# A change to a kernel

A Trainium2 kernel in raw Bass. Each change is traced through the code before it is run; then its result is given, and at the end why.

## The inputs

From the reference program:

~~~python
D_MODEL = 1024
BATCH = 1
SEQ = 256
DEPTH = 4
GRID_W = 64
CTX_LEN = 256
N_MIXERS = 3
N_A = (DEPTH + 2) // 3
N_B = (DEPTH + 1) // 3
N_C = DEPTH // 3
D_FF = 2816
FFN_CONV = 3
A_HEADS = 16
A_KV_HEADS = 4
A_HEAD_DIM = 64
A_WINDOW = 128
A_BLOCK = 128
ROPE_BASE = 10000.0
B_HEADS = 8
B_HEAD_DIM = 128
B_CONV = 3
B_CHUNK = 64
C_HEADS = 4
C_KEY_DIM = 128
C_VAL_DIM = 256
C_GATE_RANK = 16
C_GATE_TAU = 16.0
C_CHUNK = 64
NORM_EPS = 1e-5
DN_ALPHA = (2 * DEPTH) ** 0.25
DN_BETA = (8 * DEPTH) ** -0.25
kernel_name = 'hybrid_interleaved_swa_gdn_gla_prefix_dit'
~~~

The reference program's inputs, by name, type and shape:

~~~text
x: float32 [1, 256, 1024]
c: float32 [1, 1024]
ctx: float32 [1, 256, 1024]
c_ctx: float32 [1024]
ada_w: float32 [4, 1024, 6144]
ada_b: float32 [4, 6144]
ln_g: float32 [4, 2, 1024]
ln_b: float32 [4, 2, 1024]
ffn_w_up: float32 [4, 1024, 5632]
ffn_conv_w: float32 [4, 3, 2816]
ffn_conv_b: float32 [4, 2816]
ffn_w_down: float32 [4, 2816, 1024]
attn_w_qkv: float32 [2, 1024, 1536]
attn_sink: float32 [2, 16]
attn_w_o: float32 [2, 1024, 1024]
gdn_w_in: float32 [1, 1024, 4128]
gdn_conv_w: float32 [1, 3, 3072]
gdn_a_log: float32 [1, 2, 8]
gdn_dt_bias: float32 [1, 2, 8]
gdn_norm_w: float32 [1, 128]
gdn_w_o: float32 [1, 1024, 1024]
gla_w_in: float32 [1, 1024, 3104]
gla_w_gate2: float32 [1, 2, 16, 512]
gla_gate_b: float32 [1, 2, 512]
gla_norm_w: float32 [1, 256]
gla_w_o: float32 [1, 1024, 1024]
~~~

## The kernel

This version passes the check below. Parts that the changes do not touch are left out, as marked.

~~~python
from contextlib import ExitStack, contextmanager
import numpy as np
import concourse.bass as bass
from concourse import mybir
ALU = mybir.AluOpType
ACT = mybir.ActivationFunctionType
AX = mybir.AxisListType
F32 = mybir.dt.float32
F32R = mybir.dt.float32r
U8 = mybir.dt.uint8
P = 128
D = 1024
KT = D // P
CTX = 256
SEQ = 256
TOK = CTX + SEQ
TT = TOK // P
DEPTH = 4
LAYERS = 4
D_FF = 2816
FT = D_FF // P
EPS = 1e-5
ALPHA = (2 * DEPTH) ** 0.25
# ... lines 24 to 31 stand in the diff
A_Q = A_HEADS * A_HD
A_SCALE = A_HD ** -0.5
# ... lines 34 to 44 left out
CONVW = lambda l, tap: 3 * P + (l * 3 + tap) * FT
CONVB = lambda l: 3 * P + DEPTH * 3 * FT + l * FT
CVEC = 3 * P + DEPTH * 4 * FT
# ... lines 48 to 50 left out
ROWT = 7
ROWS = (96, 96, 128, 128, 128, 112, 75)
STAT = ((4, 5), (0, 1))
K_ID, K_ONE, K_MEAN, K_TRI, K_TRIB, K_STR, K_STRB, K_ROT, K_AM = [P * i for i in range(9)]
# ... lines 55 to 61 stand in the diff
    c[:, K_ID:K_ID + P] = np.eye(P)
    c[:, K_ONE:K_ONE + P] = 1
    c[:, K_MEAN:K_MEAN + P] = 1.0 / D
# ... lines 65 to 81 left out
    c[:, K_COS:K_COS + SEQ] = np.cos(ang).T[i % half]
    c[:, K_SIN:K_SIN + SEQ] = np.sin(ang).T[i % half]
# ... lines 84 to 89 stand in the diff
        m[:, n], m[:, NL + n] = up, up.T
    m[:, 2 * NL] = np.eye(P)
    return c, m.reshape(P, -1)
class Engine:
    def __init__(self, eng, own, gate):
        self.eng, self.own, self.gate = eng, own, gate
        self.at, self.turn = {}, None
    def skip(self, sem, n=1):
        k = sem.name
        self.at[k] = self.at.get(k, 0) + n
    def next(self, sem, n=1):
        self.skip(sem, n)
        v = self.at[sem.name]
        return v if self.turn is None else v + self.turn[0] * self.turn[1][sem.name]
    def step(self):
        self.skip(self.own)
        return 1
    def count(self):
        return self.next(self.own, 0)
    def stand(self):
        if self.turn is not None:
            self.eng.sem_inc(self.gate, 1)
    @contextmanager
    def loop(self, n, per):
        per = {s.name: k for s, k in per.items()}
        before = dict(self.at)
# ... lines 116 to 123 left out
def build(nc, a, out):
    with ExitStack() as ctx:
        top = [nc.sbuf_base + (-nc.sbuf_base) % 64]
        def sb(name, shape, dt=F32, at=None):
            size = int(np.prod(shape[1:])) * (1 if dt == U8 else 4)
            if at is None:
                at = top[0]
                top[0] += (size + 63) // 64 * 64
            assert at + size <= nc.sbuf_usable_end, (name, at + size)
            return nc.alloc_sbuf_tensor_at(name, shape, dt, offset=at)
        sem = lambda n: ctx.enter_context(nc.semaphore(n))
        bank = [ctx.enter_context(nc.psum_tensor(f"bank{i}", [P, 512], F32)) for i in range(8)]
        con = sb("con", [P, K_N])
        msk = sb("msk", [P, 2 * NL + 1, P], U8)
        vec = sb("vec", [P, ROWT * P])
# ... lines 139 to 145 stand in the diff
        w_lo = sb("w_lo", [P, 4, PIECE], F32R)
        U0 = top[0]
# ... lines 148 to 150 left out
        ada_w = sb("ada_w", [P, 2, UNIT])
        ada_0 = sb("ada_0", [P, ADA_SLOTS, UNIT], at=U0)
# ... lines 153 to 159 stand in the diff
        warm = sb("warm", [P, 1])
        gdp = sb("gdp", [P, 2, 2 * B_HEADS])
# ... lines 162 to 165 left out
        xin = sb("xin", [P, TT, D], at=AR0)
        rows = sb("rows", [P, ROWT, P], at=AR0 + TT * D * 4)
        msk_f = sb("msk_f", [P, 2 * NL + 1, P], at=AR0 + (TT * D + ROWT * P) * 4)
        xout = sb("xout", [P, 2, D], at=AR0)
        g = sb("g", [P, FT, TOK], at=AR0)
        gs_hi = sb("gs_hi", [P, 4, TOK], F32R, at=AR0 + FT * K4)
        gs_lo = sb("gs_lo", [P, 4, TOK], F32R, at=AR0 + (FT + 4) * K4)
        cv = sb("cv", [P, 2, TOK], at=AR0 + (FT + 8) * K4)
# ... lines 174 to 195 left out
        bt = [[sb(f"b{n}{d}", [P, 4, P], at=U0 + (7 * d + i) * K4) for i, n in enumerate(("D", "E", "AT", "NL", "T", "TT", "A"))]
              for d in range(2)]
# ... lines 198 to 208 left out
        cS = sb("cS", [P, C_HEADS, C_VD], at=LN0)
        cF = sb("cF", [P, 2, TOK], at=LN0 + 2 * K4)
        cb = sb("cb", [P, 2, TOK], at=LN0 + 4 * K4)
        clow = sb("clow", [33, TOK], at=LN0)
        cw2 = sb("cw2", [33, 2 * C_K], at=LN0 + K4)
        clg = sb("clg", [P, 3, TOK], at=LN0 + 3 * K4)
        ctw = sb("ctw", [P, KT, C_TAIL], at=LN0 + 6 * K4)
        clt = sb("clt", [P, P], at=LN0 + 6 * K4 + 1024)
        cel = sb("cel", [P, C_HEADS, TT], at=LN0 + 6 * K4 + 1536)
# ... lines 218 to 220 left out
        w_split = sem("piece_split")
# ... lines 222 to 229 stand in the diff
        st_ready = sem("silu_c_ready")
# ... lines 231 to 241 left out
        u_ready = sem("u_ready")
# ... lines 243 to 314 left out
        own = {e: sem(f"{e}_step") for e in ("sp", "act", "pe", "dve", "pool")}
        gates = {e: sem(f"{e}_turn") for e in ("sp", "act", "pe", "dve", "pool")}
# ... lines 317 to 334 left out
        toks = lambda l: slice(CTX if last(l) else 0, TOK)
        seqs = lambda l: (1,) if last(l) else (0, 1)
        half = lambda s: slice(s * CTX, s * CTX + 256)
        ident = con[:, K_ID:K_ID + P]
# ... lines 339 to 345 stand in the diff
            sp = Engine(eng, own["sp"], gates["sp"])
            unit = [0]
            def load(src, ks=KT):
                s = unit[0] % 2
                if unit[0] >= 2:
                    eng.wait_ge(w_split, sp.next(w_split, 4))
                    sp.stand()
                dst = w_raw[:, s, :].rearrange("p (k n) -> p k n", k=ks)
                eng.dma_start(dst, src).then_inc(w_loaded[s], 16)
# ... lines 355 to 362 stand in the diff
            for n, w in enumerate((a["gdn_a_log"], a["gdn_dt_bias"])):
# ... lines 364 to 373 left out
            for t, r0, src in small:
                eng.dma_start(rows[r0:r0 + src.shape[0], t, :], src).then_inc(s_con, 16)
            eng.dma_start(xin[:, 0:2, :], a["ctx"][0].rearrange("(t p) d -> p t d", p=P)).then_inc(s_in, 16)
            eng.dma_start(xin[:, 2:4, :], a["x"][0].rearrange("(t p) d -> p t d", p=P)).then_inc(s_in, 16)
# ... lines 378 to 384 stand in the diff
                    sp.skip(u_ready, 2 * KT)
                if KIND[l] == "attn":
                    for n in range(6):
                        load(column(a["attn_w_qkv"][slot], n * 256))
                    wo = a["attn_w_o"][slot]
                if l == 0:
                    eng.wait_ge(ada_done, sp.next(ada_done, ADA_SLOTS))
                    load_ada(ADA_FIRST)
                    load_ada(ADA_FIRST + 1)
                    for n in range(2):
                        load(column(wo, n * 256))
                    for n in range(ADA_FIRST + 2, ADA_UNITS):
                        load_ada(n)
                if KIND[l] == "gdn":
# ... lines 399 to 401 left out
                    eng.wait_ge(u_ready, sp.next(u_ready, KT))
# ... lines 403 to 407 left out
                if KIND[l] == "gla":
# ... lines 409 to 411 left out
                    eng.wait_ge(w2_zero, sp.next(w2_zero))
# ... lines 413 to 432 left out
            for t in range(2):
                eng.wait_ge(x_out, sp.next(x_out))
# ... lines 435 to 437 left out
        def _(eng):
            pool = Engine(eng, own["pool"], gates["pool"])
            unit = [0]
            def split(n=1):
                for _ in range(n):
# ... lines 443 to 445 left out
                    for q in range(4):
# ... lines 447 to 449 left out
                        src = w_raw[:, s, q * PIECE:(q + 1) * PIECE]
                        eng.tensor_scalar(w_hi[:, q, :], src, 1.0, 0.0, ALU.mult, ALU.add).then_inc(pool.own, pool.step())
                        eng.wait_ge(pool.own, pool.count())
                        pool.stand()
                        eng.tensor_tensor(w_lo[:, q, :], src, w_hi[:, q, :].bitcast(F32), ALU.subtract).then_inc(w_split, 1)
                    unit[0] += 1
            def new_x(l, w):
                for t in range(KT):
                    eng.wait_ge(uhi_ready, pool.next(uhi_ready))
                    T = toks(l)
                    eng.tensor_scalar(x[:, t, T], x[:, t, T], vec[:, LNG(l, w, t):LNG(l, w, t) + 1],
                                      vec[:, LNB(l, w, t):LNB(l, w, t) + 1], ALU.mult, ALU.add).then_inc(x_ready, 1)
# ... lines 462 to 482 left out
            def linear_attention():
                for d in range(2):
                    for n in range(C_HEADS * (NL + 2)):
                        h, v = divmod(n, NL + 2)
                        eng.wait_ge(f_ready, pool.next(f_ready))
                        if (d, n) == (0, 0):
                            eng.memset(cqf[:], 0.0).then_inc(pool.own, pool.step())
                            eng.memset(ckf[:], 0.0).then_inc(pool.own, pool.step())
                            eng.wait_ge(pool.own, pool.count())
# ... lines 492 to 529 left out
        def _(eng):
            act = Engine(eng, own["act"], gates["act"])
            def make_u(l_aff, w, l):
                S = toks(l)
# ... lines 534 to 546 left out
            def attention(l):
                slot, T = l // 3, toks(l)
                qts = range(T.start // P, TT)
                for n in range(5):
                    eng.wait_ge(w_done, act.next(w_done, 4))
                    for m in range(2):
                        b = bank[(n % 2) * 2 + m]
                        dst, S = (aq[:, 2 * n + m, T], T) if n < 4 else (ak[:, m, :], slice(0, TOK))
# ... lines 555 to 595 left out
            def delta_net():
                tail_hi()
                for n in range(13):
                    if n < 12:
# ... lines 600 to 606 left out
                        for m in range(2):
                            j = 2 * n + m
                            eng.wait_ge(conv_done, act.next(conv_done))
                            dst = (bq, bk, bo)[j // 8][:, j % 8, :]
# ... lines 611 to 615 left out
                    if 1 <= n <= 8:
                        for m in range(2):
                            eng.wait_ge(ss_ready, act.next(ss_ready))
                            eng.activation(brn[:, m, :], bank[4 + m][:], ACT.Sqrt, bias=con[:, K_COL + 1:K_COL + 2]).then_inc(rt_ready, 1)
                    if n < 8:
                        eng.wait_ge(act.own, act.count())
# ... lines 622 to 631 left out
                eng.wait_ge(act.own, act.count())
# ... lines 633 to 665 left out
            def linear_attention():
# ... lines 667 to 680 left out
                for i in range(8):
# ... lines 682 to 686 left out
                    eng.wait_ge(act.own, act.count())
                    eng.activation(r, r, ACT.Exp, scale=-1.0).then_inc(act.own, act.step())
                    eng.wait_ge(act.own, act.count())
                    eng.activation(r, r, ACT.Ln, bias=1.0).then_inc(l1_ready, 1)
                eng.wait_ge(la_ready, act.next(la_ready, 3))
                for d in range(2):
                    for n in range(C_HEADS * (NL + 2)):
                        h, v = divmod(n, NL + 2)
                        B, F = cb[:, h % 2, :], cF[:, n % 2, :]
                        if v == 0:
                            eng.wait_ge(cum_ready, act.next(cum_ready))
                            if (d, h) > (0, 1):
                                eng.wait_ge(act.own, act.count())
# ... lines 700 to 714 left out
            def head_finish(o, gate, heads, dim):
                for i in range(len(heads) + 2):
                    if 0 <= i - 1 < len(heads):
# ... lines 718 to 721 left out
                        eng.activation(sq[:, j % 2, :], bank[4 + j % 2][:], ACT.Sqrt, bias=con[:, K_COL + 2:K_COL + 3],
# ... lines 723 to 726 left out
                    if i - 2 >= 0:
                        for t in heads[i - 2]:
                            eng.wait_ge(og2_ready, act.next(og2_ready))
# ... lines 730 to 737 stand in the diff
                    eng.wait_ge(c_ready, act.next(c_ready))
# ... lines 739 to 741 left out
                act.skip(sq_used, 3)
                eng.wait_ge(act.own, act.count())
                eng.activation(warm[:], con[:, K_COL:K_COL + 1], ACT.Sqrt).then_inc(act.own, act.step())
# ... lines 745 to 751 stand in the diff
            for l in range(LAYERS):
                T = toks(l)
# ... lines 754 to 758 left out
                if KIND[l] == "gla":
                    act.skip(st_upd, 16)
                    linear_attention()
                    head_finish(co, cg, [(2 * h, 2 * h + 1) for h in range(C_HEADS)], C_VD)
# ... lines 763 to 781 stand in the diff
                    eng.wait_ge(w_done, act.next(w_done, 4))
                    act.stand()
                    for m in range(2):
                        f = i * 2 + m
                        eng.activation(cv[:, m, T], bank[m][:, T], ACT.Identity,
# ... lines 787 to 812 stand in the diff
                        act.stand()
                    eng.activation(gs_hi[:, slot, T], gf, ACT.Copy).then_inc(gs_h, 1)
                eng.wait_ge(g_done, act.next(g_done, 2))
                act.skip(g_done, -2)
                for f in range(4):
                    g_hi(f, g[:, f, T], False)
                with act.loop(4, {w_done: 8}) as i:
                    for j in range(4):
                        g_hi(j, g[:, bass.ds(i * 4 + 4 + j, 1), T].rearrange("p a n -> p (a n)"), True)
                for f in range(20, FT):
                    g_hi(f % 4, g[:, f, T], True)
                act.skip(w_done, 8)
# ... lines 825 to 829 left out
        def _(eng):
            pe = Engine(eng, own["pe"], gates["pe"])
            ada_n = [0]
# ... lines 833 to 855 left out
            def attention(l):
                slot, T = l // 3, toks(l)
                qts = range(T.start // P, TT)
                def rotate(t, src):
                    if t >= 2:
                        eng.wait_ge(rot_used, pe.next(rot_used))
                    eng.matmul(bank[4 + t % 2][:, 0:SEQ], con[:, K_ROT:K_ROT + P], src, start=True, stop=True).then_inc(rot_ready, 1)
                for n in range(5):
                    column_unit(u_hi, u_lo, (0, 1) if n % 2 == 0 else (2, 3), T if n < 4 else slice(0, TOK),
                                first=u_tile if n == 0 else None)
# ... lines 866 to 877 left out
                for i in range(len(items) + 3):
# ... lines 879 to 900 left out
                    if 0 <= i - 3:
# ... lines 902 to 908 left out
                        for kt in range(n):
                            mm = eng.matmul(bank[4 + t % 2][r:r + 64, qt * P:(qt + 1) * P], av[:, kt, h // 4 * 64:h // 4 * 64 + 64],
# ... lines 911 to 922 stand in the diff
            def tail_unit():
# ... lines 924 to 939 left out
            def linear_attention():
# ... lines 941 to 975 left out
                for d in range(2):
                    for n in range(C_HEADS * (NL + 2)):
# ... lines 978 to 985 left out
                        for t in range(TT):
                            tk = slice(t * P, (t + 1) * P)
                            dst = bank[n % 2][:, tk]
# ... lines 989 to 1019 left out
            def delta_net():
                for n in range(16 + 2):
# ... lines 1022 to 1027 left out
                    if 1 <= n <= 8:
                        for m in range(2):
# ... lines 1030 to 1032 left out
                            eng.matmul(bank[4 + m][:], ones, bsq[:, m, :], start=True, stop=True).then_inc(ss_ready, 1)
# ... lines 1034 to 1053 left out
                eng.matmul(bank[5][:, 64:128], ones, b_g[:].rearrange("p t h -> p (t h)"), start=True, stop=True).then_inc(gc_ready, 1)
                eng.wait_ge(sm_b, pe.next(sm_b, 2))
                mask_tri = (K_TRI, K_TRIB)
                for s in range(TT):
                    for hg in range(2):
# ... lines 1059 to 1118 left out
                        for d in range(2):
# ... lines 1120 to 1130 left out
                            for b in range(4):
                                mm = eng.matmul(bank[3 * d + 2][:, b * P:(b + 1) * P], NLm[:, b, :], Dm[:, b, :], start=True, stop=True)
# ... lines 1133 to 1158 stand in the diff
                mm = eng.matmul(bank[STAT[w][0]][:, S], meanw, x[:, t, S], start=(t == 0), stop=(t == KT - 1))
                if t == KT - 1:
                    mm.then_inc(mean_ready, 1)
            def variance_sums(l, w):
                S = toks(l)
# ... lines 1164 to 1168 left out
            def u_tile(k):
                if k not in seen:
                    seen.add(k)
                    eng.wait_ge(u_ready, pe.next(u_ready))
# ... lines 1173 to 1182 left out
                    mm = eng.transpose(bank[t][:, j * P:(j + 1) * P], xin[:, j, t * P:(t + 1) * P], ident)
                mm.then_inc(xt_done, 1)
# ... lines 1185 to 1191 stand in the diff
                if KIND[l] == "attn":
# ... lines 1193 to 1210 left out
                more = l + 1 < LAYERS
                if l == 0:
# ... lines 1213 to 1240 stand in the diff
                def down_unit(slots, start, stop):
                    for q in range(4):
                        eng.wait_ge(w_split, pe.next(w_split))
                        pe.stand()
                        if q % 2 == 0:
                            eng.wait_ge(gs_ready, pe.next(gs_ready))
                            pe.stand()
# ... lines 1248 to 1269 left out
        def _(eng):
            dve = Engine(eng, own["dve"], gates["dve"])
            def modulation(l, parts=range(6)):
                J = slice(parts[0] * KT, (parts[-1] + 1) * KT)
                b = vec[:, ADAB(l, J.start):ADAB(l, J.stop)].unsqueeze(2).to_broadcast([P, J.stop - J.start, 2])
                src = bank[6][:, 2 * J.start:2 * J.stop].rearrange("p (j s) -> p j s", s=2)
                eng.tensor_tensor(mod[:, l, J], src, b, ALU.add).then_inc(dve.own, dve.step())
                eng.wait_ge(dve.own, dve.count())
                part = lambda n: mod[:, l, n * KT:(n + 1) * KT, :]
                for w in range(2):
# ... lines 1280 to 1284 left out
                    eng.tensor_scalar(scale, part(3 * w + 1), 1.0, None, ALU.add).then_inc(dve.own, dve.step())
# ... lines 1286 to 1291 left out
                    eng.wait_ge(dve.own, dve.count())
                    eng.tensor_tensor(shift, scale, bias, ALU.mult).then_inc(dve.own, dve.step())
                    eng.wait_ge(dve.own, dve.count())
                    eng.tensor_tensor(shift, shift, part(3 * w), ALU.add).then_inc(dve.own, dve.step())
                    eng.tensor_tensor(scale, scale, gain, ALU.mult).then_inc(dve.own, dve.step())
                eng.wait_ge(dve.own, dve.count())
                eng.sem_inc(mod_ready, 1)
            def u_low(l, t):
                S = toks(l)
                eng.wait_ge(uhi_ready, dve.next(uhi_ready))
                eng.tensor_tensor(u_lo[:, t, S], u32[:, t % 2, S], u_hi[:, t, S].bitcast(F32), ALU.subtract).then_inc(u_ready, 1)
            def residual(l, w, t, b):
                for s in seqs(l):
                    ins = eng.scalar_tensor_tensor(x[:, t, half(s)], bank[b][:, half(s)], gat[:, l, w, t, s:s + 1],
# ... lines 1306 to 1332 stand in the diff
                cos, sin = con[:, K_COS:K_COS + SEQ], con[:, K_SIN:K_SIN + SEQ]
                for t in range(10):
# ... lines 1335 to 1338 left out
                    eng.wait_ge(dve.own, dve.count())
                    eng.wait_ge(rot_used, dve.next(rot_used))
                    eng.tensor_tensor(v, v, art[:, t % 2, :], ALU.add).then_inc(rope_done, 1)
# ... lines 1342 to 1347 left out
                for i in range(len(items) + 4):
                    if i < len(items):
# ... lines 1350 to 1353 left out
                        eng.wait_ge(dve.own, dve.count())
                        eng.tensor_scalar(nm, mx, -A_SCALE, nsink[:, slot, h:h + 1], ALU.mult, ALU.min).then_inc(nm_ready, 1)
                    if 0 <= i - 1 < len(items):
# ... lines 1357 to 1360 left out
                        eng.tensor_tensor(rec, es, total, ALU.add).then_inc(dve.own, dve.step())
                        eng.wait_ge(dve.own, dve.count())
                        eng.reciprocal(rec, rec).then_inc(dve.own, dve.step())
                        eng.wait_ge(dve.own, dve.count())
                        eng.tensor_scalar(pj, pj, rec, None, ALU.mult).then_inc(p_ready, 1)
                    if i >= 4 and (i - 3) % per_pair == 0:
                        t = (i - 3) // per_pair - 1
# ... lines 1368 to 1379 stand in the diff
                eng.tensor_tensor(tw_lo[:], tw[:], tw_hi[:].bitcast(F32), ALU.subtract).then_inc(tail_ready, 1)
            def conv(cb, b, w0, w2, S):
                v3 = lambda t, lo, hi: t.rearrange("p (s n) -> p s n", s=2)[:, S[0]:S[-1] + 1, lo:hi]
                eng.scalar_tensor_tensor(v3(cb, 1, 256), v3(b, 0, 255), w0, v3(cb, 1, 256), ALU.mult, ALU.add).then_inc(dve.own, dve.step())
                eng.wait_ge(dve.own, dve.count())
                eng.scalar_tensor_tensor(v3(cb, 0, 255), v3(b, 1, 256), w2, v3(cb, 0, 255), ALU.mult, ALU.add).then_inc(conv_done, 1)
            def delta_net():
                tail_low()
                for n in range(14):
                    if n < 12:
                        for m in range(2):
                            j = 2 * n + m
                            eng.wait_ge(conv_c, dve.next(conv_c))
                            conv(bc[:, m, :], bank[(n % 2) * 2 + m][:], vec[:, GDNCW(0) + j:GDNCW(0) + j + 1],
                                 vec[:, GDNCW(2) + j:GDNCW(2) + j + 1], (0, 1))
                    if 1 <= n <= 8:
                        for m in range(2):
# ... lines 1397 to 1399 left out
                            eng.wait_ge(dve.own, dve.count())
# ... lines 1401 to 1403 left out
                    if n >= 10:
                        for m in range(2):
                            dst = bv[:, :, 2 * (n - 2) + m - 16, :]
                            eng.wait_ge(tr_ready, dve.next(tr_ready))
                            eng.tensor_copy(dst, bank[6 + m][:].rearrange("p (t n) -> p t n", t=TT)).then_inc(tr_used, 1)
# ... lines 1409 to 1412 left out
                eng.tensor_tensor(b_x[:], raw[:, :, H2:], dt, ALU.add).then_inc(dve.own, dve.step())
                eng.tensor_copy(b_beta[:], raw[:, :, 0:H2]).then_inc(dve.own, dve.step())
                eng.memset(bS[:], 0.0).then_inc(dve.own, dve.step())
                eng.wait_ge(dve.own, dve.count())
                eng.scalar_tensor_tensor(b_ax[:], b_x[:], -1.0, b_x[:], ALU.mult, ALU.max).then_inc(sm_a, 1)
                eng.wait_ge(sm_b, dve.next(sm_b))
                eng.scalar_tensor_tensor(b_g[:], b_x[:], 0.0, b_ln[:], ALU.max, ALU.add).then_inc(dve.own, dve.step())
                eng.wait_ge(dve.own, dve.count())
                ea = gdp[:, 0, :].unsqueeze(1).to_broadcast([P, TT, H2])
                eng.tensor_tensor(b_g[:], b_g[:], ea, ALU.mult).then_inc(dve.own, dve.step())
                eng.wait_ge(dve.own, dve.count())
# ... lines 1424 to 1428 left out
                eng.wait_ge(dve.own, dve.count())
                eng.tensor_tensor(b_kd[:], v4(bank[5][:, 64:128]), b_ngc[:], ALU.add).then_inc(sm_a, 1)
# ... lines 1431 to 1433 left out
                for s in range(TT):
                    for hg in range(2):
# ... lines 1436 to 1438 left out
                        for d in range(2):
# ... lines 1440 to 1443 left out
                            eng.tensor_tensor(Dm[:], quad(bank[3 * d][:]), b_ngc[:, tl, c0:c0 + 4].unsqueeze(2).to_broadcast([P, 4, P]),
                                              ALU.add).then_inc(d0_ready, 1)
# ... lines 1446 to 1501 left out
                        for d in range(2):
                            tl = s if d == 0 else s ^ 1
                            dst = bo[:, hs, tl * P:(tl + 1) * P]
# ... lines 1505 to 1519 left out
            def linear_attention():
# ... lines 1521 to 1540 left out
                for d in range(2):
                    eng.memset(cS[:], 0.0).then_inc(dve.own, dve.step())
                    for n in range(stages + 2):
                        if n < stages:
# ... lines 1545 to 1550 left out
                            if v == 0:
                                eng.wait_ge(cb_ready, dve.next(cb_ready))
                                eng.sem_inc(dx_ready, 1)
# ... lines 1554 to 1564 left out
                        if n >= 2:
                            h, v = divmod(n - 2, NL + 2)
                            src = bank[n % 2][:].rearrange("p (t n) -> p t n", t=TT)
                            dst = cAT[:, h, :].rearrange("p (t n) -> p t n", t=TT)
# ... lines 1569 to 1581 left out
                    for s in range(TT):
                        tl = s if d == 0 else s ^ 1
                        for hp in range(2):
                            dst = co[:, 4 * hp:4 * hp + 4, tl * P:(tl + 1) * P]
                            src = bank[4 + hp][:].rearrange("p (a b) -> p a b", a=4)
                            eng.wait_ge(od_ready, dve.next(od_ready))
                            if d == 0:
                                eng.tensor_copy(dst, src).then_inc(bo_ready, 1)
                            else:
                                eng.tensor_tensor(dst, dst, src, ALU.add).then_inc(bo_ready, 1)
# ... lines 1592 to 1602 left out
            def head_finish(o, gate, heads, nw):
                for i in range(len(heads) + 1):
                    if i < len(heads):
# ... lines 1606 to 1608 left out
                        eng.wait_ge(dve.own, dve.count())
# ... lines 1610 to 1620 left out
            def norm(l, w, final=False):
                S = toks(l)
# ... lines 1623 to 1628 left out
                eng.wait_ge(dve.own, dve.count())
                for t in range(KT + 1):
                    if t < KT:
                        ins = eng.tensor_tensor(x[:, t, S], x[:, t, S], rstd[:, S], ALU.mult)
                        ins.then_inc(own["dve"] if final else xh_ready, 1)
                        if final:
# ... lines 1635 to 1640 stand in the diff
            eng.sem_inc(g_done, 2)
            for t in range(ROWT):
                eng.wait_ge(rows_t, dve.next(rows_t))
                eng.tensor_copy(vec[:, t * P:t * P + ROWS[t]], bank[t][:, 0:ROWS[t]]).then_inc(vec_ready, 1)
# ... lines 1645 to 1651 stand in the diff
                if t < KT:
                    eng.sem_inc(xh_ready, 1)
                if t >= 1:
                    u_low(0, t - 1)
            for l in range(LAYERS):
                T = toks(l)
# ... lines 1658 to 1664 stand in the diff
                    head_finish(bo, bg, [(h,) for h in range(B_HEADS)], GDNNW)
# ... lines 1666 to 1674 left out
                norm(l, 0)
# ... lines 1676 to 1689 stand in the diff
                        f = i * 2 + m
                        w0, w2 = (vec[:, bass.ds(f + CONVW(l, tap), 1)] for tap in (0, 2))
                        S = seqs(l)
                        v3 = lambda t, lo, hi: t.rearrange("p (s n) -> p s n", s=2)[:, S[0]:S[-1] + 1, lo:hi]
                        eng.scalar_tensor_tensor(v3(cv[:, m, :], 1, 256), v3(bank[m][:], 0, 255), w0,
                                                          v3(cv[:, m, :], 1, 256), ALU.mult, ALU.add).then_inc(dve.own, dve.step())
                        eng.wait_ge(dve.own, dve.count())
# ... lines 1697 to 1704 stand in the diff
                        eng.wait_ge(silu_done, dve.next(silu_done))
# ... lines 1706 to 1713 stand in the diff
                dve.skip(g_done, -2)
                def g_lo(slot, gf):
                    eng.wait_ge(gs_h, dve.next(gs_h))
                    dve.stand()
                    eng.tensor_tensor(gs_lo[:, slot, T], gf, gs_hi[:, slot, T].bitcast(F32), ALU.subtract).then_inc(gs_ready, 1)
                for f in range(4):
                    g_lo(f, g[:, f, T])
                with dve.loop(4, {gs_h: 4}) as i:
                    for j in range(4):
                        g_lo(j, g[:, bass.ds(i * 4 + 4 + j, 1), T].rearrange("p a n -> p (a n)"))
                for f in range(20, FT):
# ... lines 1725 to 1730 left out
            S = slice(CTX, TOK)
            eng.wait_ge(dve.own, dve.count())
            l = LAYERS - 1
            for t in range(KT):
                eng.tensor_scalar(x[:, t, S], x[:, t, S], vec[:, LNG(l, 1, t):LNG(l, 1, t) + 1],
                                  vec[:, LNB(l, 1, t):LNB(l, 1, t) + 1], ALU.mult, ALU.add).then_inc(x_fin, 1)
# ... lines 1737 to 1757 left out
~~~

## The check

Each version is built for the chip and then run in the instruction-level simulator with its race detector on. The run must end, and the outputs must be finite and agree with the reference within bounds. A version can fail by a data race, a semaphore race, a deadlock, NaN or inf, wrong values, a read of memory that it has not written, or a refusal by the build. The simulator fills memory that was never written with NaN and refuses most reads of bytes that still belong to an earlier tile. The race detector takes semaphore waits and drains, with what follows from them, as order. Queue order serves between TensorE's matmuls and transposes, except in the row-tile case below; on another engine it does not order a compute instruction's write after an earlier compute instruction's read, whatever the distance. It also counts as data races, when nothing orders them, two engines on one PSUM bank and 32-partition quadrant, reads included; two matmuls from different row tiles of one tiling mode into one bank and quadrant; and two Pool instructions in which different Q7 cores both read or both write the same 16 partitions, the cores being counted from each operand's start partition. A wait on an engine's compute instruction covers its earlier compute instructions. Most reads of SBUF or PSUM bytes last written under another tensor's name are refused, padding included.

## Change 1, to the kernel above

~~~diff
--- before.py
+++ after.py
@@ -24,8 +24,10 @@
 MOD = 6 * KT
 UNIT = KT * 256
 PIECE = UNIT // 4
-ADA_UNITS = 6 * D // 256
-ADA_FIRST = 2 * D // 256
+ADA_N = 512
+ADA_BLOCKS = 6 * D // ADA_N
+ADA_UNITS = 2 * ADA_BLOCKS
+ADA_FIRST = 2 * (2 * D // ADA_N)
 ADA_SLOTS = 6
 NEG = -1e30
 A_HEADS, A_KV, A_HD = 16, 4, 64
@@ -55,7 +57,8 @@
 K_COS = K_AM + 2 * P
 K_SIN = K_COS + SEQ
 K_COL = K_SIN + SEQ
-K_N = K_COL + 4
+K_SEL = K_COL + 4
+K_N = K_SEL + 2
 def constants():
     i = np.arange(P)
     c = np.zeros((P, K_N), np.float32)
@@ -84,6 +87,8 @@
     c[:, K_COL] = EPS / ALPHA ** 2
     c[:, K_COL + 1] = 1e-6
     c[:, K_COL + 2] = EPS
+    for n in range(2):
+        c[:, K_SEL + n] = i % 32 == n
     m = np.zeros((P, 2 * NL + 1, P), np.float32)
     for n, b in enumerate(LEVELS):
         up = (i[:, None] // (2 * b) == i // (2 * b)) & (i[:, None] % (2 * b) < b) & (i % (2 * b) >= b)
@@ -139,7 +144,8 @@
         mod = sb("mod", [P, DEPTH, MOD, 2])
         aff = sb("aff", [P, DEPTH, 4, KT, 2])
         gat = sb("gat", [P, DEPTH, 2, KT, 2])
-        sT = sb("sT", [P, KT, 2])
+        sT = sb("sT", [P, KT, 32])
+        arow = sb("arow", [P, ADA_N])
         x = sb("x", [P, KT, TOK])
         w_raw = sb("w_raw", [P, 2, UNIT])
         w_hi = sb("w_hi", [P, 4, PIECE], F32R)
@@ -153,7 +159,6 @@
         LN0 = top[0]
         sq = sb("sq", [P, 4, TOK])
         u32 = sb("u32", [P, 2, TOK])
-        acc = sb("acc", [P, 2, 2, 256], at=LN0 + 4 * 2048)
         rstd = sb("rstd", [P, TOK])
         sink = sb("sink", [P, 2, A_HEADS])
         nsink = sb("nsink", [P, 2, A_HEADS])
@@ -222,8 +227,10 @@
         w_done = sem("piece_multiplied")
         ada_loaded = [sem("ada_loaded_0"), sem("ada_loaded_1")]
         ada_0_loaded = [sem(f"ada_0_loaded_{i}") for i in range(ADA_SLOTS)]
-        ada_summed = sem("ada_products_summed")
         ada_done = sem("ada_multiplied")
+        ada_copied = sem("ada_rows_copied")
+        ada_turned = sem("ada_columns_ready")
+        st_zero = sem("silu_c_cleared")
         mod_ready = sem("modulation_ready")
         rows_t = sem("rows_transposed")
         vec_ready = sem("vectors_ready")
@@ -339,7 +346,8 @@
         ones = con[:, K_ONE:K_ONE + P]
         meanw = con[:, K_MEAN:K_MEAN + P]
         column = lambda W, c: W[:, c:c + 256].rearrange("(k p) n -> p k n", p=P)
-        k8 = lambda t: t.rearrange("p (k n) -> p k n", k=KT)
+        k4 = lambda t: t.rearrange("p (k n) -> p k n", k=4)
+        ada_half = lambda l, h, c: a["ada_w"][l][h * 512:(h + 1) * 512, c].rearrange("(k p) n -> p k n", p=P)
         block = ctx.enter_context(nc.Block())
         @block.sync
         def _(eng):
@@ -355,8 +363,9 @@
                 unit[0] += 1
             def load_ada(n):
                 if n >= ADA_FIRST + 2:
-                    eng.wait_ge(ada_summed, sp.next(ada_summed, 2))
-                eng.dma_start(k8(ada_w[:, n % 2, :]), column(a["ada_w"][0], n * 256)).then_inc(ada_loaded[n % 2], 16)
+                    eng.wait_ge(ada_done, sp.next(ada_done))
+                src = ada_half(0, n % 2, slice(n // 2 * ADA_N, (n // 2 + 1) * ADA_N))
+                eng.dma_start(k4(ada_w[:, n % 2, :]), src).then_inc(ada_loaded[n % 2], 16)
             eng.dma_start(con[:], a["consts"]).then_inc(s_con, 16)
             eng.dma_start(sink[:].rearrange("p a b -> p (a b)"),
                           a["attn_sink"].rearrange("(o s) h -> o (s h)", o=1).to_broadcast([P, 2 * A_HEADS])).then_inc(s_con, 16)
@@ -378,7 +387,8 @@
             for n in range(ADA_FIRST):
                 if n >= ADA_SLOTS:
                     eng.wait_ge(ada_done, sp.next(ada_done))
-                eng.dma_start(k8(ada_0[:, n % ADA_SLOTS, :]), column(a["ada_w"][0], n * 256)).then_inc(ada_0_loaded[n % ADA_SLOTS], 16)
+                src = ada_half(0, n % 2, slice(n // 2 * ADA_N, (n // 2 + 1) * ADA_N))
+                eng.dma_start(k4(ada_0[:, n % ADA_SLOTS, :]), src).then_inc(ada_0_loaded[n % ADA_SLOTS], 16)
             for l in range(LAYERS):
                 slot = l // 3
                 if l > 0:
@@ -730,8 +740,7 @@
                             eng.activation(u_hi[:, t, :], o[:, t, :], ACT.Copy).then_inc(oh_ready, 1)
                 eng.wait_ge(og_ready, act.next(og_ready, 2))
             def load_ada(l, slot, c):
-                src = a["ada_w"][l][:, bass.ds(c, 256)].rearrange("(k p) n -> p k n", p=P)
-                eng.dma_start(k8(ada_w[:, slot, :]), src).then_inc(ada_loaded[slot], 16)
+                eng.dma_start(k4(ada_w[:, slot, :]), ada_half(l, slot, bass.ds(c, ADA_N))).then_inc(ada_loaded[slot], 16)
             def norm_stats(l, w):
                 S = toks(l)
                 for t in range(KT):
@@ -745,7 +754,8 @@
                 eng.wait_ge(var_ready, act.next(var_ready))
                 eng.activation(rstd[:, S], bank[STAT[w][1]][:, S], ACT.Sqrt, bias=con[:, K_COL:K_COL + 1]).then_inc(std_ready, 1)
             eng.wait_ge(vec_ready, act.next(vec_ready, ROWT))
-            eng.activation(sT[:].rearrange("p k s -> p s k"), vec[:, CVEC:CVEC + 16].rearrange("p (s k) -> p s k", s=2),
+            eng.wait_ge(st_zero, act.next(st_zero))
+            eng.activation(sT[:, :, 0:2].rearrange("p k s -> p s k"), vec[:, CVEC:CVEC + 16].rearrange("p (s k) -> p s k", s=2),
                            ACT.Silu).then_inc(st_ready, 1)
             eng.wait_ge(mod_ready, act.next(mod_ready))
             make_u(0, 0, 0)
@@ -763,19 +773,18 @@
                 act.skip(w_done, 16)
                 more = l + 1 < LAYERS
                 if more:
-                    eng.wait_ge(ada_done, act.next(ada_done, ADA_UNITS))
                     if l == 0:
-                        act.skip(ada_summed, 2 * (ADA_UNITS - ADA_FIRST))
+                        eng.wait_ge(ada_done, act.next(ada_done, ADA_UNITS))
                     load_ada(l + 1, 0, 0)
-                    load_ada(l + 1, 1, 256)
+                    load_ada(l + 1, 1, 0)
                 norm_stats(l, 0)
                 if l == 0:
                     eng.wait_ge(mod_ready, act.next(mod_ready))
                 make_u(l, 1, l)
                 if more:
                     for n in range(2):
-                        eng.wait_ge(ada_done, ADA_UNITS * (l + 1) + n + 1)
-                        load_ada(l + 1, n, 512 + n * 256)
+                        eng.wait_ge(ada_done, act.next(ada_done))
+                        load_ada(l + 1, n, ADA_N)
                 def up_pair(i, load):
                     eng.wait_ge(g_done, act.next(g_done, 2))
                     act.stand()
@@ -787,26 +796,26 @@
                                        bias=vec[:, bass.ds(f + CONVB(l), 1)],
                                        scale=vec[:, bass.ds(f + CONVW(l, 1), 1)]).then_inc(conv_c, 1)
                     if load:
-                        eng.wait_ge(ada_summed, act.next(ada_summed, 2))
+                        eng.wait_ge(ada_done, act.next(ada_done))
                         act.stand()
-                        load_ada(l + 1, 0, i * 512 + 1024)
+                        load_ada(l + 1, 0, i * ADA_N + 2 * ADA_N)
                     for m in range(2):
                         eng.wait_ge(conv_done, act.next(conv_done))
                         act.stand()
                         eng.activation(cv[:, m, T], cv[:, m, T], ACT.Silu).then_inc(silu_done, 1)
                     if load:
-                        eng.wait_ge(ada_summed, act.next(ada_summed, 2))
+                        eng.wait_ge(ada_done, act.next(ada_done))
                         act.stand()
-                        load_ada(l + 1, 1, i * 512 + 1280)
+                        load_ada(l + 1, 1, i * ADA_N + 2 * ADA_N)
                     act.skip(w_done, 4)
                 per = {w_done: 8, conv_done: 2, g_done: 2}
                 if more:
-                    per[ada_summed] = 4
+                    per[ada_done] = 2
                 with act.loop(FT // 2 - 1, per) as i:
                     up_pair(i, more)
                 up_pair(FT // 2 - 1, False)
                 if more:
-                    act.skip(ada_summed, 4)
+                    act.skip(ada_done, 2)
                 def g_hi(slot, gf, wait):
                     if wait:
                         eng.wait_ge(w_done, act.next(w_done, 2))
@@ -911,12 +920,14 @@
                                             apt[:, j % 2, kt * P:(kt + 1) * P], start=(kt == 0), stop=(kt == n - 1))
                         mm.then_inc(pv_done, 1)
                     if l == 0 and i % 4 == 2 and i >= 6:
+                        n = ADA_FIRST + i // 4 - 1
                         if i == 6:
                             eng.wait_ge(mod_ready, pe.next(mod_ready))
-                        ada_sum(2 * (ADA_FIRST + i // 4 - 1), (i // 4 - 1) % 2)
+                        elif n % 2 == 0:
+                            ada_turn(n // 2 - 1)
+                        ada_unit(n % 2, ada_w, n % 2, ada_loaded[n % 2])
                 if l == 0:
-                    for n in range(2):
-                        pe.skip(ada_loaded[n], 16 * (ADA_UNITS - ADA_FIRST) // 2)
+                    ada_turn(ADA_BLOCKS - 1)
                 eng.wait_ge(o_ready, pe.next(o_ready, 2))
                 pe.skip(rot_used, 2)
                 pe.skip(exp_done, 2)
@@ -1133,26 +1144,21 @@
                             mm.then_inc(s_done, 1)
                 eng.wait_ge(bo_ready, pe.next(bo_ready, 2))
                 eng.wait_ge(st_upd, pe.next(st_upd, 2))
-            def ada_unit(j0, ring=ada_w):
-                s = ada_n[0] % (2 if ring is ada_w else ADA_SLOTS)
-                loaded = (ada_loaded if ring is ada_w else ada_0_loaded)[s]
+            def ada_unit(h, ring, slot, loaded):
                 eng.wait_ge(loaded, pe.next(loaded, 16))
                 pe.stand()
-                for m in range(2):
-                    dst = bank[6][:, bass.ds((j0 + m) * 2, 2)] if not isinstance(j0, int) else bank[6][:, (j0 + m) * 2:(j0 + m) * 2 + 2]
-                    for k in range(KT):
-                        mm = eng.matmul(dst, ring[:, s, k * 256 + m * P:k * 256 + (m + 1) * P], sT[:, k, :],
-                                        start=(k == 0), stop=(k == KT - 1))
+                for j in range(4):
+                    mm = eng.matmul(bank[7][32 * j:32 * j + 32, :], sT[:, 4 * h + j, :], ring[:, slot, j * ADA_N:(j + 1) * ADA_N],
+                                    start=(h == 0), stop=(h == 1))
                 mm.then_inc(ada_done, 1)
-                ada_n[0] += 1
-            def ada_sum(j0, slot):
-                eng.wait_ge(ada_summed, pe.next(ada_summed, 2))
+            def ada_turn(n):
+                eng.wait_ge(ada_copied, pe.next(ada_copied))
                 pe.stand()
-                for m in range(2):
-                    for q in range(2):
-                        mm = eng.matmul(bank[6][:, bass.ds((j0 + m) * 2 + q, 1)], acc[:, slot, q, m * P:(m + 1) * P],
-                                        ones[:, 0:1], start=True, stop=True)
-                mm.then_inc(ada_done, 1)
+                for m in range(4):
+                    j = n * 4 + m
+                    dst = bank[6][:, j * 2:j * 2 + 2] if isinstance(n, int) else bank[6][:, bass.ds(j * 2, 2)]
+                    mm = eng.matmul(dst, arow[:, m * P:(m + 1) * P], con[:, K_SEL:K_SEL + 2], start=True, stop=True)
+                mm.then_inc(ada_turned, 1)
             def mean_sum(l, w, t):
                 eng.wait_ge(r_ready, pe.next(r_ready))
                 S = toks(l)
@@ -1185,7 +1191,10 @@
             eng.wait_ge(xt_copied, pe.next(xt_copied, KT))
             eng.wait_ge(st_ready, pe.next(st_ready))
             for n in range(ADA_FIRST):
-                ada_unit(2 * n, ada_0)
+                if n >= 2 and n % 2 == 0:
+                    ada_turn(n // 2 - 1)
+                ada_unit(n % 2, ada_0, n % ADA_SLOTS, ada_0_loaded[n % ADA_SLOTS])
+            ada_turn(ADA_FIRST // 2 - 1)
             for l in range(LAYERS):
                 T = toks(l)
                 seen.clear()
@@ -1213,28 +1222,27 @@
                     eng.wait_ge(mod_ready, pe.next(mod_ready))
                 if more:
                     for n in range(2):
-                        ada_unit(2 * n)
+                        ada_unit(n, ada_w, n, ada_loaded[n])
                 def up_pair(i, first=None):
                     column_unit(u_hi, u_lo, (0, 1), T, first=first)
-                    if more and first is None:
-                        ada_sum(i * 4 + 2, 1)
+                    if more:
+                        ada_turn(i)
+                        ada_unit(0, ada_w, 0, ada_loaded[0])
                     eng.wait_ge(g_done, pe.next(g_done, 2))
                     pe.stand()
                     column_unit(u_hi, u_lo, (2, 3), T)
                     if more:
-                        ada_sum(i * 4 + 4, 0)
+                        ada_unit(1, ada_w, 1, ada_loaded[1])
                     eng.wait_ge(conv_done, pe.next(conv_done, 2))
                     pe.stand()
                 up_pair(0, u_tile)
                 per = {w_split: 8, conv_done: 2, g_done: 2}
                 if more:
-                    per[ada_summed] = 4
+                    per = {**per, ada_copied: 1, ada_loaded[0]: 16, ada_loaded[1]: 16}
                 with pe.loop(FT // 2 - 1, per) as i:
                     up_pair(i + 1)
                 if more:
-                    ada_sum(2 * ADA_UNITS - 2, 1)
-                    for n in range(2):
-                        pe.skip(ada_loaded[n], 16 * (FT // 2))
+                    ada_turn(ADA_BLOCKS - 1)
                     eng.wait_ge(mod_ready, pe.next(mod_ready))
                 eng.wait_ge(g_done, pe.next(g_done, 2))
                 pe.skip(g_done, -2)
@@ -1306,27 +1314,13 @@
                                                    x[:, t, half(s)], ALU.mult, ALU.add)
                     if s == 1:
                         ins.then_inc(r_ready, 1)
-            def ada_products(s, ks=range(KT), free=True):
-                if ks[0] == 0:
-                    eng.wait_ge(ada_loaded[s], dve.next(ada_loaded[s], 16))
+            def ada_copy(first=False):
+                eng.wait_ge(ada_done, dve.next(ada_done, 2))
+                dve.stand()
+                if not first:
+                    eng.wait_ge(ada_turned, dve.next(ada_turned))
                     dve.stand()
-                    if free:
-                        eng.wait_ge(ada_done, dve.next(ada_done))
-                        dve.stand()
-                for k in ks:
-                    if k > 0:
-                        eng.wait_ge(dve.own, dve.count())
-                        dve.stand()
-                    for q in range(2):
-                        wk, c = ada_w[:, s, k * 256:(k + 1) * 256], sT[:, k, q:q + 1]
-                        if k == 0:
-                            eng.tensor_scalar(acc[:, s, q, :], wk, c, None, ALU.mult).then_inc(dve.own, dve.step())
-                        elif k < KT - 1:
-                            eng.scalar_tensor_tensor(acc[:, s, q, :], wk, c, acc[:, s, q, :],
-                                                     ALU.mult, ALU.add).then_inc(dve.own, dve.step())
-                        else:
-                            eng.scalar_tensor_tensor(acc[:, s, q, :], wk, c, acc[:, s, q, :],
-                                                     ALU.mult, ALU.add).then_inc(ada_summed, 1)
+                eng.tensor_copy(arow[:], bank[7][:]).then_inc(ada_copied, 1)
             def attention(l):
                 slot, T = l // 3, toks(l)
                 qts = range(T.start // P, TT)
@@ -1368,12 +1362,8 @@
                         eng.wait_ge(oh_ready, dve.next(oh_ready))
                         eng.tensor_tensor(u_lo[:, t, T], bank[4 + t % 2][:, T], u_hi[:, t, T].bitcast(F32),
                                           ALU.subtract).then_inc(o_ready, 1)
-                    if l == 0 and i < 4 * (ADA_UNITS - ADA_FIRST):
-                        if i == 0:
-                            eng.wait_ge(u_ready, KT)
-                            eng.sem_inc(gates["dve"], 1)
-                        n, k = divmod(i, 4)
-                        ada_products(n % 2, range(2 * k, 2 * k + 2), n >= 2)
+                    if l == 0 and i % 8 == 3 and i >= 11:
+                        ada_copy(i == 11)
                 eng.wait_ge(rope_done, dve.next(rope_done, 10))
             def tail_low():
                 eng.wait_ge(tail_h, dve.next(tail_h))
@@ -1635,6 +1625,7 @@
                             dve.skip(own["dve"])
                     if t >= 1 and not final:
                         u_low(l, t - 1)
+            eng.memset(sT[:], 0.0).then_inc(st_zero, 1)
             eng.wait_ge(s_con, dve.next(s_con, 16 * 18))
             eng.tensor_copy(msk[:], msk_f[:]).then_inc(dve.own, dve.step())
             eng.tensor_scalar(nsink[:], sink[:], -1.0, None, ALU.mult).then_inc(dve.own, dve.step())
@@ -1645,7 +1636,9 @@
             for t in range(KT):
                 eng.wait_ge(xt_done, dve.next(xt_done))
                 eng.tensor_copy(x[:, t, :], bank[t][:]).then_inc(xt_copied, 1)
-            eng.wait_ge(ada_done, dve.next(ada_done, ADA_FIRST))
+            for n in range(ADA_FIRST // 2):
+                ada_copy(n == 0)
+            eng.wait_ge(ada_turned, dve.next(ada_turned))
             modulation(0, range(2))
             eng.wait_ge(xt_copied, dve.next(xt_copied, KT))
             for t in range(KT + 1):
@@ -1658,7 +1651,7 @@
                 if KIND[l] == "attn":
                     attention(l)
                 if l == 0:
-                    eng.wait_ge(ada_done, dve.next(ada_done, 2))
+                    eng.wait_ge(ada_turned, dve.next(ada_turned))
                     modulation(0, range(2, 6))
                 if KIND[l] == "gdn":
                     delta_net()
@@ -1676,14 +1669,9 @@
                 more = l + 1 < LAYERS
                 per = {conv_c: 2, silu_done: 2, w_done: 8, own["dve"]: 2}
                 if more:
-                    eng.wait_ge(u_ready, KT * (2 * l + 2))
-                    eng.sem_inc(gates["dve"], 1)
-                    for n in range(2):
-                        dve.skip(ada_loaded[n], 16)
-                    per = {**per, own["dve"]: 2 + 4 * (KT - 1), ada_loaded[0]: 16, ada_loaded[1]: 16, ada_done: 2}
+                    ada_copy(True)
+                    per = {**per, ada_done: 2, ada_turned: 1}
                 with dve.loop(FT // 2, per) as i:
-                    if more:
-                        ada_products(0)
                     for m in range(2):
                         eng.wait_ge(conv_c, dve.next(conv_c))
                         dve.stand()
@@ -1697,8 +1685,6 @@
                         dve.stand()
                         eng.scalar_tensor_tensor(v3(cv[:, m, :], 0, 255), v3(bank[m][:], 1, 256), w2,
                                                  v3(cv[:, m, :], 0, 255), ALU.mult, ALU.add).then_inc(conv_done, 1)
-                    if more:
-                        ada_products(1)
                     eng.wait_ge(w_done, dve.next(w_done, 8))
                     dve.stand()
                     for m in range(2):
@@ -1706,8 +1692,10 @@
                         dve.stand()
                         eng.tensor_tensor(g[:, bass.ds(i * 2 + m, 1), T].rearrange("p a n -> p (a n)"), cv[:, m, T],
                                           bank[2 + m][:, T], ALU.mult).then_inc(g_done, 1)
+                    if more:
+                        ada_copy()
                 if more:
-                    eng.wait_ge(ada_done, dve.next(ada_done, 2))
+                    eng.wait_ge(ada_turned, dve.next(ada_turned))
                     modulation(l + 1)
                 dve.skip(g_done, FT)
                 eng.wait_ge(g_done, dve.next(g_done, 2))
~~~

### Trace

1. The hunks, in order.
- Constants: `ADA_N = 512`, `ADA_BLOCKS` = 6144/512 = 12, `ADA_UNITS` = 24, `ADA_FIRST` = 2·(2048/512) = 8.
- Constants: `K_SEL` adds two columns to `con`, with value `i % 32 == n`.
- SBUF: `sT` becomes [128, 8, 32], `arow` [128, 512] is new, `acc` goes.
- Semaphores: `ada_summed` goes; `ada_copied`, `ada_turned`, `st_zero` arrive. `k4` and `ada_half` replace `k8`.
- SP: `load_ada` and the `ada_0` loop load half-blocks (512 rows by 512 columns) and wait on `ada_done`.
- ACT: waits `st_zero`, writes `sT[:, :, 0:2]`, loads half-blocks, waits `ada_done` in place of `ada_summed`.
- PE: `ada_unit` writes four quadrants of bank 7; `ada_turn` writes bank 6 from `arow`. Both run in the prelude, layer 0 attention and the FFN.
- DVE: `ada_products` goes; `ada_copy` moves bank 7 to `arow`; one memset of `sT`.

2. Arithmetic. `ada_half` gives rows `h*512 + k*128 + p`. PE pairs chunk j of the slot with `sT[:, 4 * h + j, :]`, which is row block 4h+j, so the contraction indices agree. Quadrant j holds the sum over blocks j and 4+j, in rows 0 and 1 of that quadrant. `ada_turn` computes arow-slice transposed times `con[:, K_SEL:K_SEL + 2]`, so out[c, n] adds rows n, 32+n, 64+n, 96+n. That is the full sum, 128 columns per m, at bank 6 columns 2j and 2j+1 with j = 4n+m. Block 11 ends at j = 47, column 95, which matches `modulation`. A slot takes 4·512 = 2048 elements = `UNIT`.

3. Is the bank 7 accumulation legal? Each output is 32 partitions by 512 fp32, exactly one bank. The Trainium skill's PSUM page says that a first matmul clears bits over the bank in the quadrants it writes. `start=(h == 0)` therefore clears its own quadrant alone, and h=1 adds. All four use K = 128, so they differ in column tile only, and the same page allows column tiles to share a bank. The TensorE page lists 96 as a legal output start. Some builder objection to 96 cannot be excluded, but no printed line shows one.

4. Are all bytes written before they are read? `eng.memset(sT[:], 0.0).then_inc(st_zero, 1)` covers columns 2 to 31. ACT waits `st_zero` before Silu, and PE waits `st_ready`. All 128 rows of bank 7 are then written (zeros outside rows 0 and 1 of each quadrant), so the full `tensor_copy(arow[:], bank[7][:])` reads no unwritten byte. Growth is 8 bytes of `con`, 960 of `sT` and 2048 of `arow`, about 3 KiB; the total cannot be formed.

5. Prelude. Units 0 to 7; turns before units 2, 4, 6 and after 7, four in all. DVE copies wait `ada_done` 2, 4, 6, 8, and copies 2 to 4 wait `ada_turned` 1, 2, 3; then 4 before `modulation`. Unit 2 overwrites bank 7 only after `ada_turn(0)` waited `ada_copied` 1. Banks 6 and 7 held transposes; PE waits `xt_copied` for all eight first. SP waits `ada_done` 1 and 2 for units 6 and 7 into slots 0 and 1, which fits units 0 and 1.

6. Layer 0 attention. With 16 heads and 4 query tiles there are 64 items. PE has i = 0..66, and units fall at i = 6, 10, ..., 66, n = 8..23. Turns come at n = 10, 12, ..., 22 (blocks 4..10), then `ada_turn(11)` after the loop. DVE has i = 0..67, with copies at 11, 19, ..., 67, eight of them. PE at i = 14 waits for the copy at DVE i = 11, which needs unit 9 from PE i = 10. DVE's last copy at 67 needs unit 23 from PE i = 66. No cycle in the printed stages. SP: before unit 8 it waits 8; load 10 waits 9, load 23 waits 22, each being the unit that frees the slot. Whether attention itself uses bank 7 stands in left-out lines; it is not decided here.

7. Counts entering the FFN: `ada_done` 24. DVE's `ada_turned` is 4 + 7 + 1 = 12, equal to PE's 4 + 8. `ada_copied` is 12 on both sides. PE's `ada_loaded` wait has 8 loads per slot, now waited one by one, so the old `pe.skip` is not missed.

8. FFN trips, l = 0. PE: units of block 0, then `up_pair(i)` for i = 0..10 does `ada_turn(i)` and the two units of block i+1, then `ada_turn(11)`; 24 units, 12 turns. DVE: `ada_copy(True)` waits 26, then 11 trips wait 28..48 with `ada_turned` 13..23, then 24 before `modulation(1)`. ACT: loads block 0, waits 25 and 26 to load block 1, then trip i waits 27+2i and 28+2i and loads block i+2, i = 0..9, ending at block 11. `act.skip(ada_done, 2)` brings ACT to 48. The `per` tables: DVE `ada_done: 2, ada_turned: 1`, own 2; PE 16 and 16 and `ada_copied: 1`; ACT `ada_done: 2`. All equal the body.

9. Can the FFN lock? Middle trip, PE `up_pair(5)`: `ada_turn(5)` needs DVE's copy at the end of trip 4, which needs block 5's units from `up_pair(4)`, loaded in ACT trip 3. ACT trip 4's second load waits block 5 h1, which PE issues after the column unit whose `g_done` comes from DVE trip 3. Everything points backward. In trip 0, block 1 is loaded after `make_u`, and DVE's first copy follows `norm`. No cycle.

10. The removed wait. Layers 1 and 2 no longer wait `ada_done` before `load_ada(l + 1, 0, 0)`, while ACT's loop reached only block 10. Could the DMA overwrite slots that block 11's matmuls read? ACT's `g_hi(..., True)` does `eng.wait_ge(w_done, act.next(w_done, 2))` for down-unit pieces, which PE issues after `up_pair(10)`, and a wait on an engine's compute instruction covers its earlier compute instructions. Closed.

11. Banks around the FFN. Bank 6 is rewritten after PE waited `mod_ready`. The last bank 7 read precedes `ada_copied`, which `ada_turn(11)` waits on before any down matmul. The removed DVE waits on `u_ready` guarded `acc`, which lay inside `u32`; `arow` has its own bytes. `arow` is rewritten with `first` only after `ada_turned` was awaited before a `modulation`.

12. Unseen uses of `k8`, `acc` or `ada_summed` in left-out lines would fail the build; no printed line has one. The riskiest new access is ACT's unguarded reload of `ada_w` before `norm_stats(l, 0)` in layers 1 and 2, closed by the `w_done` wait in `g_hi`. Next is bank 7 reuse, closed by `eng.wait_ge(ada_copied, pe.next(ada_copied))`. No fault found; a pass is expected.

Verdict before the run: it passes the check (chance of passing: 80 in 100).

### Result

The version passed the check. It also gave the right result on a Trainium2 chip.

## Why change 1 passed

A near version deadlocked:

~~~text
DeadlockException: Deadlock detected!
simulate(): machine quiescent with 28 timeline(s) still parked — deadlock:
  core 0 I-16195: parked on SemWait { wait: SyncWait { sync_type: semaphore, id: 116, ant_name: Some("ada_columns_ready"), wait_mode: sem_ge_imm, wait_value: Some(5), wait_reg: None }, receive_overhead_ns: 7 }
  core 0 I-200: parked on SemWait { wait: SyncWait { sync_type: semaphore, id: 114, ant_name: Some("ada_multiplied"), wait_mode: sem_ge_imm, wait_value: Some(11), wait_reg: None }, receive_overhead_ns: 0 }
[cut]
~~~

From that version to this one:

~~~diff
--- before.py
+++ after.py
@@ -1364,5 +1364,5 @@
                                           ALU.subtract).then_inc(o_ready, 1)
                     if l == 0 and i % 8 == 3 and i >= 11:
-                        ada_copy()
+                        ada_copy(i == 11)
                 eng.wait_ge(rope_done, dve.next(rope_done, 10))
             def tail_low():
~~~

The easiest place to break is the handshake between `ada_copy` and `ada_turn` around `arow`. Each later copy must wait until the earlier block has been turned, but a turn in its own place waits for its copy.

The prelude copies blocks 0 to 3 and then waits for `ada_turned` 4 before `modulation(0, range(2))`. Every turn so far has therefore been awaited. The first copy in layer 0 attention, block 4 at i = 11, has nothing further to wait for, and `ada_copy(i == 11)` skips the wait. The next seven copies wait for 5 to 11, and the wait before `modulation(0, range(2, 6))` takes 12.

The near version calls `ada_copy()` there. Its block 4 copy then asks for `ada_turned` 5, the turn of block 4, while `ada_turn(4)` waits for `ada_copied` 5, which that same copy would give. The message shows `ada_columns_ready` parked at 5, likely this DVE copy. `ada_multiplied` parked at 11 is likely SP before load 12: PE has finished units 0 to 9, so the count stays at 10.

The rule comes from the code and the message: a wait may not ask for an increment that depends on the waiter's own later step. The same flag stands in the prelude's `ada_copy(n == 0)` and the FFN's `ada_copy(True)`.

The trace in hindsight. Step 7 decided it: "4 + 7 + 1 = 12" holds only because the copy at i = 11 takes no `ada_turned` wait; recounted, it agrees with PE's 4 + 8. Step 6 found no cycle but did not quote the flag `i == 11`, on which that depends, and step 12 named other accesses as riskiest.

Step 6's 64 items and its doubt about bank 7 in attention rested on left-out lines; so did the unformed space total of step 4 and the unseen uses in step 12. The pass settles these for the check, together with step 3's output start at 96, and the run on the chip gave the right result too.

To carry over. When a copy-and-turn handshake over one buffer is entered from several places, check at each entry whether the last turn was already awaited; if it was, the first copy must not wait for one more.
